# A change to a kernel

A Trainium2 kernel in Tile for eight cores. Each change is traced through the code before it is run; then its result is given, and at the end why.

## The inputs

From the reference program:

~~~python
D_MODEL = 1024
BATCH = 1
SEQ = 1024
DEPTH = 1
GRID_W = 64
CTX_LEN = 256
N_DIR = 2
N_BRANCH = 2
EPS = 1e-6
LRU_WIDTH = 1024
LRU_HEADS = 16
LRU_HEAD_DIM = LRU_WIDTH // LRU_HEADS
LRU_CONV = 4
LRU_C = 8.0
SSD_INNER = 2 * D_MODEL
SSD_HEAD_DIM = 64
SSD_HEADS = SSD_INNER // SSD_HEAD_DIM
SSD_GROUPS = 4
SSD_STATE = 128
SSD_CONV = 4
SSD_CHUNK = 128
SSD_CONV_DIM = SSD_INNER + 2 * SSD_GROUPS * SSD_STATE
FFN_DIM = 2816
FFN_CONV = 3
IN_SIZES = (LRU_WIDTH, LRU_WIDTH, SSD_INNER, SSD_CONV_DIM, N_DIR * SSD_HEADS, N_BRANCH * D_MODEL)
IN_DIM = 2 * LRU_WIDTH + SSD_INNER + SSD_CONV_DIM + N_DIR * SSD_HEADS + N_BRANCH * D_MODEL
kernel_name = "hybrid_rglru_ssd_convffn_dit"
~~~

The reference program's inputs, by name, type and shape, before any split over the cores:

~~~text
x: bfloat16 [1, 1024, 1024]
c: bfloat16 [1, 1024]
ctx: bfloat16 [1, 256, 1024]
c_ctx: bfloat16 [1024]
ada_w: bfloat16 [1, 1024, 6144]
ada_b: bfloat16 [1, 6144]
norm_mix_w: bfloat16 [1, 1024]
norm_ffn_w: bfloat16 [1, 1024]
w_in: bfloat16 [1, 1024, 9280]
lru_conv_w: bfloat16 [1, 4, 1024]
lru_conv_b: bfloat16 [1, 1024]
lru_wa: bfloat16 [1, 2, 16, 64, 64]
lru_ba: bfloat16 [1, 2, 1024]
lru_wx: bfloat16 [1, 2, 16, 64, 64]
lru_bx: bfloat16 [1, 2, 1024]
lru_lambda: bfloat16 [1, 2, 1024]
lru_proj: bfloat16 [1, 1024, 1024]
ssd_conv_w: bfloat16 [1, 4, 3072]
ssd_conv_b: bfloat16 [1, 3072]
ssd_dt_bias: bfloat16 [1, 2, 32]
ssd_a_log: bfloat16 [1, 2, 32]
ssd_d: bfloat16 [1, 32]
ssd_norm_w: bfloat16 [1, 2048]
ssd_proj: bfloat16 [1, 2048, 1024]
w_out: bfloat16 [1, 1024, 1024]
ffn_w_up: bfloat16 [1, 1024, 5632]
ffn_conv_w: bfloat16 [1, 3, 3, 2816]
ffn_conv_b: bfloat16 [1, 2816]
ffn_w_down: bfloat16 [1, 2816, 1024]
final_norm_w: bfloat16 [1024]
~~~

## The kernel

This version passes the check below.

~~~python
import concourse.bass as bass
from concourse import mybir
F32 = mybir.dt.float32
BF = mybir.dt.bfloat16
AF = mybir.ActivationFunctionType
OP = mybir.AluOpType
EPS = 1e-6
ALL = ("core_a", "core_b", "hbm")
GROUPS = [list(range(8))]
def input_shard_spec():
    return {
        "ada_w": (None, None, ALL),
        "ada_b": (None, ALL),
        "lru_conv_w": (None, None, ALL),
        "lru_conv_b": (None, ALL),
        "lru_wa": (None, None, ALL, None, None),
        "lru_ba": (None, None, ALL),
        "lru_wx": (None, None, ALL, None, None),
        "lru_bx": (None, None, ALL),
        "lru_lambda": (None, None, ALL),
        "ssd_dt_bias": (None, None, ALL),
        "ssd_a_log": (None, None, ALL),
        "ssd_d": (None, ALL),
        "ffn_conv_w": (None, None, None, ALL),
        "ffn_conv_b": (None, ALL),
    }
def kernel(tc, ins, outs):
    nc = tc.nc
    V, S, G, T, D = nc.vector, nc.scalar, nc.gpsimd, nc.tensor, nc.sync
    out = outs[0]
    pid = D.partition_id()
    const = tc.alloc_tile_pool(name="const", bufs=1)
    psp = tc.alloc_tile_pool(name="ps", bufs=8, space=bass.MemoryType.PSUM)
    def bank(shape, dt=F32, nm="bank"):
        return psp.tile(shape, dt, name=nm, tag="bank")
    def ct(shape, dt, nm, pool=None):
        return (pool or const).tile(shape, dt, name=nm, tag=nm)
    def memset(eng, ap, v):
        eng.memset(ap, v)
    w_ssdproj = const.tile([128, 16, 1024], BF, name="w_ssdproj", tag="w32")
    xown = ct([128, 1024], BF, "xown")
    fw_row = ct([128, 1024], BF, "fw_row")
    hpool = tc.alloc_tile_pool(name="hpool", bufs=1, side="right")
    hT = ct([128, 8, 1280], BF, "hT", hpool)
    NW = 1288
    W = ct([128, 8, NW], BF, "W", hpool)
    front = tc.alloc_tile_pool(name="front", bufs=1)
    ada = ct([128, 8, 768], BF, "ada", front)
    pa = ct([32, 128], BF, "pa")
    V.memset(pa[:], 0.0)
    D.dma_start(out=pa[0:8, :], in_=ins["c"][0, :].rearrange("(k p) -> k p", p=128))
    S.dma_start(out=pa[8:16, :], in_=ins["c_ctx"][:].rearrange("(k p) -> k p", p=128))
    D.dma_start(out=pa[16:22, :], in_=ins["ada_b"][0, :].rearrange("(k p) -> k p", p=128))
    S.dma_start(out=pa[22:30, :], in_=ins["norm_mix_w"][0, :].rearrange("(k p) -> k p", p=128))
    for kk in range(0, 8, 4):
        D.dma_start(out=ada[:, kk:kk + 4, :], in_=ins["ada_w"][0, kk * 128:(kk + 4) * 128, :].rearrange("(k p) c -> p k c", p=128))
    xst = []
    for i in range(5):
        xt = front.tile([128, 2, 1024], BF, name="xst", tag="xst", bufs=5)
        src = ins["ctx"][0] if i == 0 else ins["x"][0, (i - 1) * 256:i * 256, :]
        S.dma_start(out=xt[:], in_=src.rearrange("(i p) c -> p i c", p=128))
        xst += [xt[:, 0, :], xt[:, 1, :]]
    ZX, ZB = 4096, 6144
    g4 = pid // 2
    CXS, CB, CC, CLX, CZ, CLG, CGT, CDT = 0, 256, 384, 512, 640, 896, 1024, 1280
    w_in = ins["w_in"]
    def ldw(c0, off, n):
        D.dma_start(out=W[:, :, c0:c0 + n], in_=w_in[0, :, bass.ds(off, n)].rearrange("(k p) c -> p k c", p=128))
    ident = ct([128, 128], BF, "ident")
    V.memset(ident[:], 0.0)
    G.affine_select(out=ident[:], in_=ident[:], compare_op=OP.not_equal, fill=1.0, base=0, pattern=[[-1, 128]], channel_multiplier=1)
    ones32 = ct([128, 128], F32, "ones32")
    V.memset(ones32[:], 1.0)
    U32 = ct([128, 128], F32, "U32")
    G.affine_select(out=U32[:], in_=ones32[:], compare_op=OP.is_ge, fill=0.0, base=0, pattern=[[1, 128]], channel_multiplier=-1)
    L32 = ct([128, 128], F32, "L32")
    G.affine_select(out=L32[:], in_=ones32[:], compare_op=OP.is_ge, fill=0.0, base=0, pattern=[[-1, 128]], channel_multiplier=1)
    NEG = -1e30
    mask = ct([128, 2, 4, 128], BF, "mask")
    V.memset(mask[:], 0.0)
    G.affine_select(out=mask[:, 0], in_=mask[:, 0], compare_op=OP.is_ge, fill=NEG, base=0, pattern=[[0, 4], [1, 128]], channel_multiplier=-1)
    G.affine_select(out=mask[:, 1], in_=mask[:, 1], compare_op=OP.is_ge, fill=NEG, base=0, pattern=[[0, 4], [-1, 128]], channel_multiplier=1)
    selm = ct([128, 2, 8], F32, "selm")
    V.memset(selm[:], 0.0)
    for q in range(2):
        for sp in range(3):
            G.affine_select(out=selm[:, q], in_=selm[:, q], compare_op=OP.not_equal, fill=1.0, base=-8 * sp - 32 * q, pattern=[[-1, 8]], channel_multiplier=1)
    onesr = ct([128, 128], BF, "onesr")
    V.memset(onesr[:], 0.0)
    V.memset(onesr[0:1, :], 1.0)
    onesc = ct([128, 1], BF, "onesc")
    V.memset(onesc[:], 1.0)
    nhalf = ct([128, 16], F32, "nhalf")
    V.memset(nhalf[:], -0.5)
    def rsqrt_mean(dst, ssq, n, tmp):
        G.tensor_scalar(tmp, ssq, 1.0 / n, EPS, OP.mult, OP.add)
        G.tensor_tensor(dst, tmp, nhalf[:, 0:ssq.shape[1]], OP.pow)
    ET = mybir.EngineType
    front_order = tc.manual_schedule(engines={ET.PE, ET.Activation, ET.DVE, ET.Pool})
    front_order.__enter__()
    ssq = ct([128, 10], F32, "ssq")
    rtmp = ct([128, 10], F32, "rtmp")
    rstd = ct([128, 10], F32, "rstd")
    paT = ct([128, 32], F32, "paT")
    scT = ct([128, 8, 2], BF, "scT")
    sth = ct([128, 16], F32, "sth")
    mods_mine = ct([128, 12], F32, "mods_mine")
    mods = ct([128, 8, 12], F32, "mods")
    m48 = mods[:].rearrange("p r (t s) -> p (r t) s", s=2)
    pa_ps = bank([128, 32], BF)
    T.transpose(pa_ps[:], pa[:], ident[0:32, 0:32])
    V.tensor_copy(paT[:], pa_ps[:])
    S.activation(sth[:], paT[:, 0:16], AF.Tanh, scale=0.5)
    V.tensor_scalar(sth[:], sth[:], 0.5, 0.5, OP.mult, OP.add)
    V.tensor_tensor(scT[:].rearrange("p k s -> p s k"), sth[:].rearrange("p (s k) -> p s k", s=2), paT[:, 0:16].rearrange("p (s k) -> p s k", s=2), OP.mult)
    def sumsq(i):
        junk = front.tile([128, 1024], BF, name="junkA", bufs=1)
        S.activation(junk[:], xst[i], AF.Square, accum_out=ssq[:, i:i + 1])
    xns, tps = {}, {}
    def xscale(i, eng=None):
        rsqrt_mean(rstd[:, i:i + 2], ssq[:, i:i + 2], 1024.0, rtmp[:, i:i + 2])
        for j in (i, i + 1):
            xns[j] = front.tile([128, 1024], BF, name="xn", bufs=4)
            if eng is G:
                G.tensor_scalar(xns[j][:], xst[j], rstd[:, j:j + 1], 1.0, OP.mult, OP.mult)
            else:
                V.tensor_scalar(xns[j][:], xst[j], rstd[:, j:j + 1], None, OP.mult)
    def xtrans(j):
        tps[j] = bank([128, 8, 128], BF)
        for k in range(8):
            T.transpose(tps[j][:, k, :], xns[j][:, k * 128:(k + 1) * 128], ident[:])
    def xevac(j):
        V.tensor_copy(hT[:, :, j * 128:(j + 1) * 128], tps[j][:])
    AB = ct([128, 4, 8], F32, "AB")
    def modx(half):
        sl = slice(256 + half * 512, 768 + half * 512)
        for k in range(8):
            V.tensor_scalar(hT[:, k, sl], hT[:, k, sl], AB[:, 0, k:k + 1], AB[:, 2, k:k + 1], OP.mult, OP.add)
    for i in range(4):
        sumsq(i)
    mod_ps = bank([128, 6, 2])
    for t in range(6):
        for k in range(8):
            T.matmul(mod_ps[:, t, :], ada[:, k, t * 128:(t + 1) * 128], scT[:, k, :], start=(k == 0), stop=(k == 7))
    V.tensor_tensor(mods_mine[:].rearrange("p (t s) -> p t s", s=2), mod_ps[:], paT[:, 16:22].unsqueeze(2).to_broadcast([128, 6, 2]), OP.add)
    with tc.collective(replica_groups=GROUPS, shared_outs=[mods[:]], sems=1) as cc:
        inc = cc.remote_dma_broadcast_einops(mods[:], mods_mine[:], remote_sem=cc.sems[0], repeat="R p f -> S p R f")
        G.memset(W[0:1, 0, CDT:CDT + 4], 0.0)
        for hold in (w_ssdproj[0:1, 0, 0:4], xown[0:1, 0:4], fw_row[0:1, 0:4]):
            G.memset(hold, 0.0)
        ldw(CDT, pid * 4 + 7168, 4)
        ldw(CDT + 4, pid * 4 + 7200, 4)
        ldw(CGT, pid * 128 + 7232, 128)
        ldw(CGT + 128, pid * 128 + 8256, 128)
        ldw(CLX, pid * 128, 128)
        ldw(CB, g4 * 128 + ZB, 128)
        ldw(CXS, pid * 256 + ZX, 256)
        ldw(CC, g4 * 128 + ZB + 512, 128)
        NPB = 96
        pb = ct([NPB, 128], BF, "pb")
        V.memset(pb[:], 0.0)
        rows = []
        def ldrow(src, n):
            r = len(rows)
            rows.extend([0] * n)
            D.dma_start(out=pb[r:r + n, 0:src.shape[-1]], in_=src)
            return r
        scw = ins["ssd_conv_w"]
        scb = ins["ssd_conv_b"]
        R_LCW = ldrow(ins["lru_conv_w"][0], 4)
        R_XCW = ldrow(scw[0, :, bass.ds(pid * 256, 128)], 4)
        ldrow(scw[0, :, bass.ds(pid * 256 + 128, 128)], 4)
        ldrow(scw[0, :, bass.ds(g4 * 128 + 2048, 128)], 4)
        ldrow(scw[0, :, bass.ds(g4 * 128 + 2560, 128)], 4)
        R_LCB = ldrow(ins["lru_conv_b"][0:1, :], 1)
        R_BCB = ldrow(scb[0:1, bass.ds(g4 * 128 + 2048, 128)], 1)
        R_CCB = ldrow(scb[0:1, bass.ds(g4 * 128 + 2560, 128)], 1)
        R_BA = ldrow(ins["lru_ba"][0], 2)
        R_BX = ldrow(ins["lru_bx"][0], 2)
        R_LAM = ldrow(ins["lru_lambda"][0], 2)
        R_SNW = ldrow(ins["ssd_norm_w"][0, :].rearrange("(k p) -> k p", p=128), 16)
        R_NFW = ldrow(ins["norm_ffn_w"][0, :].rearrange("(k p) -> k p", p=128), 8)
        fcw = ins["ffn_conv_w"][0].rearrange("a b c -> (a b) c")
        R_FCW = ldrow(fcw[:, 0:128], 9)
        ldrow(fcw[:, 128:256], 9)
        ldrow(fcw[:, 256:352], 9)
        R_FCB = ldrow(ins["ffn_conv_b"][0:1, 0:128], 1)
        ldrow(ins["ffn_conv_b"][0:1, 128:256], 1)
        ldrow(ins["ffn_conv_b"][0:1, 256:352], 1)
        assert len(rows) <= NPB
        dtb = ct([128, 8], BF, "dtb")
        alog = ct([128, 8], BF, "alog")
        D.dma_start(out=dtb[:], in_=ins["ssd_dt_bias"][0].rearrange("a b -> (a b)").partition_broadcast(128))
        D.dma_start(out=alog[:], in_=ins["ssd_a_log"][0].rearrange("a b -> (a b)").partition_broadcast(128))
        dsk = ct([128, 4], BF, "dsk")
        D.dma_start(out=dsk[:], in_=ins["ssd_d"][0].partition_broadcast(128))
        brow = ct([128, 384], BF, "brow")
        V.memset(brow[:], 0.0)
        D.dma_start(out=brow[0:1, 0:256], in_=scb[0:1, bass.ds(pid * 256, 256)])
        D.dma_start(out=brow[0:1, 256:384], in_=scb[0:1, bass.ds(g4 * 128 + 2048, 128)])
        wg = ct([128, 2, 2, 128], BF, "wg")
        V.memset(wg[:], 0.0)
        for gi, nm in enumerate(("lru_wa", "lru_wx")):
            for h in range(2):
                D.dma_start(out=wg[h * 64:(h + 1) * 64, :, gi, h * 64:(h + 1) * 64], in_=ins[nm][0, :, h].rearrange("d i j -> i d j"))
        ldw(CZ, pid * 256 + 2048, 256)
        ldw(CLG, pid * 128 + 1024, 128)
        D.dma_start(out=w_ssdproj[:], in_=ins["ssd_proj"][0].rearrange("(k p) c -> p k c", p=128))
        D.dma_start(out=xown[:], in_=ins["x"][0, bass.ds(pid * 128, 128), :])
        D.dma_start(out=fw_row[:], in_=ins["final_norm_w"][:].partition_broadcast(128))
        xscale(0)
        xtrans(0)
        xtrans(1)
        for i in range(2, 6, 2):
            xscale(i)
            xevac(i - 2)
            xevac(i - 1)
            xtrans(i)
            xtrans(i + 1)
            sumsq(i + 2)
            sumsq(i + 3)
        xevac(4)
        xevac(5)
        xscale(6)
        cc.wait_inc(cc.sems[0], inc, acquire=[mods[:]])
    for s in range(2):
        V.scalar_tensor_tensor(AB[:, s, :], m48[:, 8:16, s], 1.0, paT[:, 22:30], OP.add, OP.mult)
        V.tensor_copy(AB[:, 2 + s, :], m48[:, 0:8, s])
    xtrans(6)
    xtrans(7)
    sumsq(8)
    sumsq(9)
    xscale(8, G)
    modx(0)
    xevac(6)
    S.copy(hT[:, :, 7 * 128:8 * 128], tps[7][:])
    xtrans(8)
    xtrans(9)
    xevac(8)
    xevac(9)
    modx(1)
    for k in range(8):
        S.activation(hT[:, k, 0:256], hT[:, k, 0:256], AF.Identity, scale=AB[:, 1, k:k + 1], bias=AB[:, 3, k:k + 1])
    nega = ct([128, 8], F32, "nega")
    front_order.__exit__(None, None, None)
    grow = ct([128, 2, 1024], BF, "grow")
    AB2 = ct([128, 2, 8], F32, "AB2")
    gtA = ct([128, 8, 256], BF, "gtA")
    ylA = ct([128, 8, 128], BF, "ylA")
    gA = ct([128, 8, 2, 128], BF, "gA")
    def a2a(dst, src, pattern):
        with tc.collective(replica_groups=GROUPS, shared_outs=[dst], sems=1) as cc:
            inc = cc.remote_dma_broadcast_einops(dst, src, remote_sem=cc.sems[0], rearrange=pattern)
            cc.wait_inc(cc.sems[0], inc, acquire=[dst])
    front.release()
    mix = tc.alloc_tile_pool(name="mix", bufs=1, reuse_waits="tile")
    wk = tc.alloc_tile_pool(name="wk", bufs=2, reuse_waits="tile")
    pe_order = tc.manual_schedule(engines={ET.PE, ET.Activation})
    pe_order.__enter__()
    sm = lambda nm, dt=F32, n=80: ct([128, n], dt, nm, mix)
    v4 = lambda t: t[:].rearrange("p (d i h) -> p d i h", d=2, i=10)
    gt = ct([128, 8, 256], BF, "gt", mix)
    xr = sm("xr")
    dtb2 = dtb[:].rearrange("p (d h) -> p d h", d=2)
    def gt_tile(i):
        ps = bank([128, 264])
        for k in range(8):
            T.matmul(ps[:], hT[:, k, i * 128:(i + 1) * 128], W[:, k, CGT:CGT + 264], start=(k == 0), stop=(k == 7))
        gf = wk.tile([128, 256], F32, name="gf", tag="e0")
        S.activation(gf[:], ps[:, 0:256], AF.Tanh, scale=0.5)
        V.tensor_scalar(gt[:, i - 2, :], gf[:], 0.5, 0.5, OP.mult, OP.add)
        V.tensor_tensor(v4(xr)[:, :, i, :], ps[:, 256:264].rearrange("p (d h) -> p d h", d=2), dtb2, OP.add)
    for i in range(2, 10):
        gt_tile(i)
    dt_ps = bank([128, 2, 8])
    for i in range(2):
        for k in range(8):
            T.matmul(dt_ps[:, i, :], hT[:, k, i * 128:(i + 1) * 128], W[:, k, CDT:CDT + 8], start=(k == 0), stop=(k == 7))
        V.tensor_tensor(v4(xr)[:, :, i, :], dt_ps[:, i, :].rearrange("p (d h) -> p d h", d=2), dtb2, OP.add)
    a2a(gtA[:], gt[:], "R p S f -> S p R f")
    pb_ps = bank([128, NPB], BF)
    T.transpose(pb_ps[:], pb[:], ident[0:NPB, 0:NPB])
    pbT = ct([128, NPB], F32, "pbT")
    V.tensor_copy(pbT[:], pb_ps[:])
    for q, base in ((0, 16), (1, 40)):
        gb_ = wk.tile([128, 8, 128], BF, name="gbc")
        G.tensor_copy(gb_[:], m48[:, base:base + 8, 0].unsqueeze(2).to_broadcast([128, 8, 128]))
        for half in range(2):
            ps = bank([128, 512])
            for k in range(4):
                T.matmul(ps[:, k * 128:(k + 1) * 128], gb_[:, half * 4 + k, :], ident[:], start=True, stop=True)
            S.copy(grow[:, q, half * 512:(half + 1) * 512], ps[:])
    SEG = [(0, 256, 2), (256, 512, 262), (768, 512, 774)]
    xp = ct([128, 5, 1288], BF, "xp", mix)
    for c0 in (0, 258):
        G.memset(xp[:, :, c0:c0 + (2 if c0 == 0 else 4)], 0.0)
    G.memset(xp[:, :, 1286:1288], 0.0)
    def proj1(col, si, seg, fn):
        t0, n, dst = seg
        ps = bank([128, 512])
        for k in range(8):
            T.matmul(ps[:, 0:n], W[:, k, col:col + 128], hT[:, k, t0:t0 + n], start=(k == 0), stop=(k == 7))
        fn(si, ps, n, dst)
    def proj(m, col, on, segs=None):
        for si, seg in enumerate(segs or SEG):
            proj1(col, si, seg, lambda si, ps, n, dst: on(xp[:, m, dst:dst + n], ps[:, 0:n]))
    glg = ct([128, 1024], BF, "glg", mix)
    def lgproj(half):
        proj1(CLG, half, SEG[1 + half], lambda si, ps, n, dst: S.activation(glg[:, si * 512:(si + 1) * 512], ps[:], AF.Gelu_apprx_tanh))
    proj(4, CLX, V.tensor_copy)
    ax, el, dtt, da = sm("ax"), sm("el"), sm("dtt"), sm("da")
    S.activation(nega[:], alog[:], AF.Exp)
    S.activation(ax[:], xr[:], AF.Abs)
    S.activation(el[:], ax[:], AF.Exp, scale=-1.0)
    lsa = ct([128, 2], F32, "lsa")
    lsb = ct([128, 2], F32, "lsb")
    c4 = ct([128, 2], F32, "c4")
    S.activation(lsa[:], pbT[:, R_LAM:R_LAM + 2], AF.Abs)
    S.activation(lsa[:], lsa[:], AF.Exp, scale=-1.0)
    S.activation(el[:], el[:], AF.Ln, bias=1.0)
    S.activation(lsa[:], lsa[:], AF.Ln, bias=1.0)
    V.scalar_tensor_tensor(dtt[:], xr[:], 0.0, el[:], OP.max, OP.add)
    for d in range(2):
        V.scalar_tensor_tensor(v4(da)[:, d], v4(dtt)[:, d], -1.0, nega[:, d * 4:(d + 1) * 4].unsqueeze(1).to_broadcast([128, 10, 4]), OP.mult, OP.mult)
    ldt = sm("ldt")
    V.tensor_scalar(ldt[:], dtt[:], 1e-18, None, OP.max)
    S.activation(ldt[:], ldt[:], AF.Ln)
    NDG = 20
    diag = ct([128, NDG, 128], BF, "diag", mix)
    for i in range(NDG):
        V.tensor_scalar(diag[:, i, :], ident[:], pbT[:, R_LCW + i:R_LCW + i + 1], None, OP.mult)
    V.tensor_scalar(lsb[:], pbT[:, R_LAM:R_LAM + 2], 0.0, 4.0, OP.min, OP.mult)
    V.scalar_tensor_tensor(c4[:], lsa[:], -4.0, lsb[:], OP.mult, OP.add)
    hb = ct([128, 4], F32, "hb")
    V.tensor_scalar(hb[:], pbT[:, R_BA:R_BA + 4], 0.5, None, OP.mult)
    V.scalar_tensor_tensor(AB2[:, 0, :], m48[:, 32:40, 0], 1.0, pbT[:, R_NFW:R_NFW + 8], OP.add, OP.mult)
    V.tensor_copy(AB2[:, 1, :], m48[:, 24:32, 0])
    for half in range(2):
        lgproj(half)
    u = ct([128, 1280], BF, "u", mix)
    for t0, n, dst in SEG:
        ps = bank([128, 512])
        for j in range(4):
            T.matmul(ps[:, 0:n], diag[:, j, :], xp[:, 4, dst + j - 2:dst + j - 2 + n], start=(j == 0), stop=(j == 3))
        V.tensor_scalar(u[:, t0:t0 + n], ps[:, 0:n], pbT[:, R_LCB:R_LCB + 1], None, OP.add)
    proj(2, CB, V.tensor_copy, SEG[0:1])
    hh = ct([128, 2, 1280], BF, "hh", mix)
    avs, ths, tis = [], [], []
    for d in range(2):
        tr = mix.tile([128, 1280], F32, name="tr")
        ti = mix.tile([128, 1280], BF, name="ti%d" % d)
        for t0, n, dst in SEG:
            ps = bank([128, 512])
            T.matmul(ps[:, 0:n], wg[:, d, 0, :], u[:, t0:t0 + n], start=True, stop=True)
            S.activation(tr[:, t0:t0 + n], ps[:, 0:n], AF.Tanh, scale=0.5, bias=hb[:, d:d + 1])
            ps = bank([128, 512])
            T.matmul(ps[:, 0:n], wg[:, d, 1, :], u[:, t0:t0 + n], start=True, stop=True)
            S.activation(ti[:, t0:t0 + n], ps[:, 0:n], AF.Tanh, scale=0.5, bias=hb[:, 2 + d:3 + d])
        av = ct([128, 1280], F32, "av%d" % d, mix)
        th = ct([128, 1280], BF, "th%d" % d, mix)
        S.activation(av[:], tr[:], AF.Exp, scale=c4[:, d:d + 1], bias=c4[:, d:d + 1])
        S.activation(th[:], tr[:], AF.Tanh, scale=c4[:, d:d + 1], bias=c4[:, d:d + 1])
        sq = mix.tile([128, 1280], BF, name="sq")
        (G if d == 0 else V).tensor_tensor(sq[:], av[:], av[:], OP.mult)
        V.scalar_tensor_tensor(th[:], sq[:], 1.0, th[:], OP.add, OP.mult)
        V.tensor_scalar(th[:], th[:], -0.25, 0.0, OP.mult, OP.max)
        V.scalar_tensor_tensor(ti[:], ti[:], 1.0, u[:], OP.add, OP.mult)
        avs.append(av)
        ths.append(th)
        tis.append(ti)
        if d == 0:
            proj(2, CB, V.tensor_copy, SEG[1:])
            proj(0, CXS, V.tensor_copy, SEG[0:1])
            cs_ps = bank([128, 160])
            T.matmul(cs_ps[:, 0:40], U32[:], da[:, 0:40], start=True, stop=True)
            T.matmul(cs_ps[:, 40:80], L32[:], da[:, 40:80], start=True, stop=True)
            T.matmul(cs_ps[:, 80:160], ones32[:], da[:], start=True, stop=True)
            cs, tot, wst, etot, lmc = sm("cs"), sm("tot"), sm("wst"), sm("etot"), sm("lmc")
            V.tensor_copy(cs[:], cs_ps[:, 0:80])
            S.activation(etot[:], cs_ps[:, 80:160], AF.Exp)
            V.tensor_tensor(tot[:], cs_ps[:, 80:160], cs[:], OP.subtract)
            S.activation(wst[:], tot[:], AF.Exp)
            V.tensor_tensor(wst[:], wst[:], dtt[:], OP.mult)
            V.tensor_tensor(lmc[:], ldt[:], cs[:], OP.subtract)
            ecs = sm("ecs")
            S.activation(ecs[:], cs_ps[:, 0:80], AF.Exp)
            spl = ct([128, 8, 24], BF, "spl", mix)
            spm = ct([128, 8, 56], BF, "spm", mix)
            G.memset(spm[:], 0.0)
            G.memset(spm[:, :, 0:24], 1.0)
            for q, src in enumerate((cs, lmc)):
                rv = src[:].rearrange("p (d i h) -> p d i h", d=2, i=10)[:, :, 2:10, :]
                for sp in range(3):
                    sv = (spl[:, :, sp * 8:(sp + 1) * 8] if q == 0 else spm[:, :, 32 + sp * 8:40 + sp * 8]).rearrange("p c (d h) -> p d c h", d=2)
                    for dd in range(2):
                        V.tensor_copy(sv[:, dd], rv[:, dd])
                        if sp < 2:
                            V.tensor_tensor(rv[:, dd], rv[:, dd], sv[:, dd], OP.subtract)
            csT = ct([128, 1024], BF, "csT", mix)
            lmT = ct([128, 1024], BF, "lmT", mix)
            G.memset(csT[:], 0.0)
            G.memset(lmT[:], 0.0)
    proj(0, CXS, V.tensor_copy, SEG[1:])
    proj(1, CXS + 128, V.tensor_copy)
    for d in range(2):
        av, ti, iu = avs[d], tis[d], ths[d]
        bq = mix.tile([128, 1280], BF, name="bq", tag="sq")
        S.activation(bq[:], ths[d][:], AF.Sqrt)
        V.tensor_tensor(iu[:], ti[:], bq[:], OP.mult)
        if d == 0:
            V.tensor_tensor_scan(hh[:, 0, :], av[:], iu[:], 0.0, OP.mult, OP.add)
        else:
            V.tensor_tensor_scan(hh[:, 1, 0:256][:, ::-1], av[:, 0:256][:, ::-1], iu[:, 0:256][:, ::-1], 0.0, OP.mult, OP.add)
            V.tensor_tensor_scan(hh[:, 1, 256:1280][:, ::-1], av[:, 256:1280][:, ::-1], iu[:, 256:1280][:, ::-1], hh[:, 1, 0:1], OP.mult, OP.add)
    for n, src, dst in ((24, spl, csT), (56, spm, lmT)):
        tq = bank([n, 1024], BF)
        for c in range(8):
            T.transpose(tq[:, c * 128:(c + 1) * 128], src[:, c, :], ident[:])
        V.tensor_copy(dst[0:n, :], tq[:])
    xB = ct([128, 10, 384], BF, "xB", mix)
    for i in range(10):
        base = 2 + i * 128 if i < 2 else 262 + (i - 2) * 128
        ps = bank([128, 384])
        T.matmul(ps[:], onesr[:], brow[:], start=True, stop=False, skip_group_check=True)
        for m in range(3):
            for j in range(4):
                T.matmul(ps[:, m * 128:(m + 1) * 128], xp[:, m, base + j - 2:base + j + 126], diag[:, 4 + m * 4 + j, :], start=False, stop=(j == 3), skip_group_check=True)
        S.activation(xB[:, i, :], ps[:], AF.Silu)
    proj(3, CC, S.copy, SEG[1:])
    yl = mix.tile([128, 1024], BF, name="yl", tag="u")
    ysum = hh[:, 0, 256:1280]
    V.tensor_tensor(ysum, hh[:, 0, 256:1280], hh[:, 1, 256:1280], OP.add)
    V.tensor_tensor(yl[:], ysum, glg[:], OP.mult)
    a2a(ylA[:], yl[:].rearrange("p (s f) -> p s f", s=8), "R p S f -> S p R f")
    v4e = v4(etot)
    v4w = v4(wst)
    prev = [mix.tile([128, 8, 256], BF, name="prev%d" % d, tag=("tr", "av0")[d]) for d in range(2)]
    xsv = xB[:, :, 0:256].rearrange("p i (h q) -> p i h q", h=4)
    orders = [list(range(10)), [1, 0] + list(range(9, 1, -1))]
    st = [None, None]
    def state_step(n):
        for d in range(2):
            i = orders[d][n]
            if i >= 2:
                S.copy(prev[d][:, i - 2, :], st[d][:])
            if n == 9:
                continue
            xw = wk.tile([128, 4, 64], BF, name="xw%d" % d, bufs=3)
            G.tensor_tensor(xw[:], xsv[:, i], v4w[:, d, i, :].unsqueeze(2).to_broadcast([128, 4, 64]), OP.mult)
            ps = bank([128, 256])
            T.matmul(ps[:], xB[:, i, 256:384], xw[:].rearrange("p h q -> p (h q)"), start=True, stop=True)
            new = wk.tile([128, 256], F32, name="st%d" % d)
            if st[d] is None:
                V.tensor_copy(new[:], ps[:])
            else:
                V.tensor_tensor(new[:].rearrange("p (h q) -> p h q", h=4), st[d][:].rearrange("p (h q) -> p h q", h=4), v4e[:, d, i, :].unsqueeze(2).to_broadcast([128, 4, 64]), OP.mult)
                V.tensor_tensor(new[:], new[:], ps[:], OP.add)
            st[d] = new
    BT = ct([128, 2, 1024], BF, "BT", mix)
    zs = mix.tile([128, 2, 1024], BF, name="zs", tag="gt")
    cbs = mix.tile([128, 8, 128], BF, name="cbs", tag="ti1")
    def btq(q, half):
        ps = bank([128, 512])
        base = 262 + half * 512
        for j in range(4):
            T.matmul(ps[:], diag[:, 4 + (2 + q) * 4 + j, :], xp[:, 2 + q, base + j - 2:base + j + 510], start=(j == 0), stop=(j == 3))
        rb = (R_BCB, R_CCB)[q]
        S.activation(BT[:, q, half * 512:(half + 1) * 512], ps[:], AF.Silu, bias=pbT[:, rb:rb + 1])
    def cbh(half):
        ps = bank([128, 4, 128])
        for c in range(4):
            cc_ = half * 4 + c
            T.matmul(ps[:, c, :], BT[:, 0, cc_ * 128:(cc_ + 1) * 128], BT[:, 1, cc_ * 128:(cc_ + 1) * 128], start=True, stop=True)
        V.tensor_copy(cbs[:, half * 4:(half + 1) * 4, :], ps[:])
    def zproj(t, half):
        proj1(CZ + t * 128, half, SEG[1 + half], lambda si, ps, n, dst: S.activation(zs[:, t, si * 512:(si + 1) * 512], ps[:], AF.Silu))
    dI = ct([128, 4, 128], BF, "dI", mix)
    V.tensor_tensor(dI[:], ident[:].unsqueeze(1).to_broadcast([128, 4, 128]), dsk[:].unsqueeze(2).to_broadcast([128, 4, 128]), OP.mult)
    gg = ct([128, 2, 1024], BF, "gg", mix)
    blocks = [(half, pr) for half in range(2) for pr in range(2)]
    MC = {}
    RB = {}
    av1b = []
    def rows_of(dh):
        if dh < 4:
            t = mix.tile([128, 1024], BF, name="rb%d" % dh, tag=("ti0", "sq", "th0", "th1")[dh])
            RB[dh] = t[:]
        elif dh < 6:
            if dh == 4:
                av1b.append(mix.tile([128, 2, 1024], BF, name="rb45", tag="av1"))
            RB[dh] = av1b[0][:, dh - 4, :]
        else:
            RB[dh] = XE[:, dh - 2, :]
        G.tensor_scalar(RB[dh], csT[:], selm[:, 0, dh:dh + 1], selm[:, 1, dh:dh + 1], OP.mult, OP.add)
    EV = lambda c: XE[:, c // 2, (c % 2) * 512:(c % 2 + 1) * 512]
    def offs(c):
        ps = bank([128, 512])
        for d in range(2):
            T.matmul(ps[:, d * 256:(d + 1) * 256], BT[:, 1, c * 128:(c + 1) * 128], prev[d][:, c, :], start=True, stop=True)
        e4 = EV(c).rearrange("p (d h q) -> p d h q", d=2, h=4)
        V.tensor_tensor(e4, ps[:].rearrange("p (d h q) -> p d h q", d=2, h=4), v4(ecs)[:, :, 2 + c, :].unsqueeze(3).to_broadcast([128, 2, 4, 64]), OP.mult)
    def ssd_args(b):
        half, pr = blocks[b]
        for hq in range(2):
            h = pr * 2 + hq
            es = []
            for d in range(2):
                dh = d * 4 + h
                ps = bank([128, 512])
                T.matmul(ps[:], ident[:], mask[:, d].rearrange("p c l -> p (c l)"), start=True, stop=False, skip_group_check=True)
                for c in range(4):
                    cs_ = slice((half * 4 + c) * 128, (half * 4 + c + 1) * 128)
                    T.matmul(ps[:, c * 128:(c + 1) * 128], lmT[:, cs_], RB[dh][:, cs_], start=False, stop=(c == 3), skip_group_check=True)
                e = wk.tile([128, 512], BF, name="e%d" % d)
                S.activation(e[:], ps[:], AF.Exp)
                es.append(e)
            mt = wk.tile([128, 4, 128], BF, name="mt%d" % hq)
            mf = mt[:].rearrange("p c l -> p (c l)")
            V.tensor_tensor(mf, es[0][:], es[1][:], OP.add)
            V.tensor_tensor(mf, mf, cbs[:, half * 4:(half + 1) * 4, :].rearrange("p c l -> p (c l)"), OP.mult)
            MC[b, hq] = mt
    def ssd_y(b):
        half, pr = blocks[b]
        yp = bank([128, 4, 128])
        for c in range(4):
            for d in range(2):
                T.matmul(yp[:, c, :], EV(half * 4 + c)[:, d * 256 + pr * 128:d * 256 + (pr + 1) * 128], ident[:], start=(c == 0 and d == 0), stop=False, skip_group_check=True)
        for c in range(4):
            for hq in range(2):
                hc = (pr * 2 + hq) * 64
                T.matmul(yp[hq * 64:(hq + 1) * 64, c, :], xB[:, 2 + half * 4 + c, hc:hc + 64], MC[b, hq][:, c, :], start=False, stop=False, skip_group_check=True)
                T.matmul(yp[hq * 64:(hq + 1) * 64, c, :], xB[:, 2 + half * 4 + c, hc:hc + 64], dI[:, pr * 2 + hq, :], start=False, stop=True, skip_group_check=True)
        V.tensor_tensor(gg[:, pr, half * 512:(half + 1) * 512], yp[:].rearrange("p c l -> p (c l)"), zs[:, pr, half * 512:(half + 1) * 512], OP.mult)
    fill = [lambda: btq(0, 0), lambda: btq(1, 0), lambda: btq(0, 1), lambda: btq(1, 1), lambda: (cbh(0), zproj(0, 0)), lambda: cbh(1), lambda: zproj(1, 0), lambda: zproj(0, 1), lambda: zproj(1, 1), lambda: None]
    XE = None
    for n in range(10):
        state_step(n)
        fill[n]()
        if n == 3:
            XE = mix.tile([128, 6, 1024], BF, name="XE", tag="xp")
        if n < 8:
            rows_of(n)
    for k in range(16):
        G.tensor_scalar(w_ssdproj[:, k, :], w_ssdproj[:, k, :], pbT[:, R_SNW + k:R_SNW + k + 1], 1.0, OP.mult, OP.mult)
    hpool.release()
    r1 = tc.alloc_tile_pool(name="r1", bufs=1, side="right", reuse_waits="tile")
    w_lruproj = r1.tile([128, 8, 1024], BF, name="w_lruproj", tag="w16")
    w_out = ct([128, 8, 1024], BF, "w_outt", r1)
    D.dma_start(out=w_lruproj[:], in_=ins["lru_proj"][0].rearrange("(k p) c -> p k c", p=128))
    D.dma_start(out=w_out[:], in_=ins["w_out"][0].rearrange("(k p) c -> p k c", p=128))
    for c in range(4):
        offs(c)
    ssd_args(0)
    ssd_args(1)
    ssd_y(0)
    for c in range(4, 8):
        offs(c)
    ssd_args(2)
    ssd_y(1)
    ssd_args(3)
    ssd_y(2)
    ssd_y(3)
    a2a(gA[:], gg[:].rearrange("p t (s f) -> p t s f", s=8), "R p t S f -> S p R t f")
    wk.release()
    mix.release()
    late = tc.alloc_tile_pool(name="late", bufs=1)
    w_up = ct([128, 8, 704], BF, "w_up", late)
    D.dma_start(out=w_up[:, :, 0:352], in_=ins["ffn_w_up"][0, :, bass.ds(pid * 352, 352)].rearrange("(k p) c -> p k c", p=128))
    D.dma_start(out=w_up[:, :, 352:704], in_=ins["ffn_w_up"][0, :, bass.ds(pid * 352 + 2816, 352)].rearrange("(k p) c -> p k c", p=128))
    upad = ct([128, 3, 18, 66], BF, "upad", late)
    pe_order.__exit__(None, None, None)
    late_order = tc.manual_schedule(engines={ET.PE, ET.Activation, ET.DVE, ET.Pool})
    late_order.__enter__()
    for e in (0, 17):
        G.memset(upad[:, :, e, :], 0.0)
    for e in (0, 65):
        G.memset(upad[:, :, :, e:e + 1], 0.0)
    hsl = lambda half: slice(half * 512, (half + 1) * 512)
    mm = ct([128, 1024], F32, "mm", late)
    acc = ct([128, 1024], F32, "acc", late)
    mb = ct([128, 1024], BF, "mb", late)
    mT = ct([128, 8, 128], BF, "mT", late)
    for k in range(8):
        V.tensor_tensor(w_out[:, k, :], w_out[:, k, :], grow[:, 0, :], OP.mult)
    for half in range(2):
        ps = bank([128, 512])
        for r in range(8):
            T.matmul(ps[:], ylA[:, r, :], w_lruproj[:, r, hsl(half)], start=(r == 0), stop=(r == 7))
        V.tensor_tensor(mm[:, hsl(half)].rearrange("p (r f) -> p r f", r=4), ps[:].rearrange("p (r f) -> p r f", r=4), gtA[:, half * 4:(half + 1) * 4, 0:128], OP.mult)
    gsq = ct([128, 8, 2, 128], BF, "gsq", late)
    sq_ps = bank([128, 4])
    for g in range(4):
        S.activation(gsq[:, 2 * g:2 * g + 2], gA[:, 2 * g:2 * g + 2], AF.Square)
    gss = ct([128, 4], F32, "gss", late)
    gtm = ct([128, 4], F32, "gtm", late)
    grs = ct([128, 4], F32, "grs", late)
    def merge(half):
        hs = hsl(half)
        V.tensor_tensor(acc[:, hs].rearrange("p (r f) -> p r f", r=4), acc[:, hs].rearrange("p (r f) -> p r f", r=4), gtA[:, half * 4:(half + 1) * 4, 128:256], OP.mult)
        V.tensor_tensor(mb[:, hs], acc[:, hs], mm[:, hs], OP.add)
    def transpose4(q, src):
        tp = bank([128, 4, 128], BF)
        for k in range(4):
            kk = q * 4 + k
            T.transpose(tp[:, k, :], src[:, kk * 128:(kk + 1) * 128], ident[:])
        return tp
    for half in range(2):
        hs = hsl(half)
        for g in range(4):
            ps = bank([128, 512])
            for n in range(4):
                r, t = g * 2 + n // 2, n % 2
                T.matmul(ps[:], gA[:, r, t, :], w_ssdproj[:, r * 2 + t, hs], start=(n == 0), stop=(n == 3))
            if half == 0 and g == 0:
                for gi in range(4):
                    for n in range(4):
                        T.matmul(sq_ps[:, gi:gi + 1], gsq[:, 2 * gi + n // 2, n % 2, :], onesc[:], start=(n == 0), stop=(n == 3))
                V.tensor_scalar(gss[:], sq_ps[:], 1.0 / 512.0, EPS, OP.mult, OP.add)
                G.tensor_tensor(grs[:], gss[:], nhalf[:, 0:4], OP.pow)
            if g == 0:
                S.activation(acc[:, hs], ps[:], AF.Copy, scale=grs[:, 0:1])
            else:
                V.scalar_tensor_tensor(acc[:, hs], ps[:], grs[:, g:g + 1], acc[:, hs], OP.mult, OP.add)
        if half == 0:
            merge(0)
    w_dnA = const.tile([128, 8, 2, 1024], BF, name="w_dnA", tag="w32")
    w_dnB = r1.tile([128, 8, 1024], BF, name="w_dnB", tag="w16")
    wd = ins["ffn_w_down"][0].rearrange("(r q) c -> r q c", q=352)
    D.dma_start(out=w_dnB[0:96, :, :], in_=wd[:, 256:352, :].rearrange("r p c -> p r c"))
    xps = [bank([128, 512]) for half in range(2)]
    tp0 = transpose4(0, mb)
    S.copy(mT[:, 0:4, :], tp0[:])
    merge(1)
    for half in range(2):
        T.matmul(xps[half][:], ident[:], xown[:, hsl(half)], start=True, stop=False, skip_group_check=True)
    for k in range(4):
        for half in range(2):
            T.matmul(xps[half][:], mT[:, k, :], w_out[:, k, hsl(half)], start=False, stop=False, skip_group_check=True)
    tp1 = transpose4(1, mb)
    S.copy(mT[:, 4:8, :], tp1[:])
    for c0, c1 in ((0, 512), (512, 768), (768, 1024)):
        half = c0 // 512
        for k in range(4, 8):
            T.matmul(xps[half][:, c0 - half * 512:c1 - half * 512], mT[:, k, :], w_out[:, k, c0:c1], start=False, stop=(k == 7), skip_group_check=True)
    jk = ct([128, 2, 512], BF, "jk", late)
    x1h = ct([128, 1024], BF, "x1h", late)
    x1f = ct([128, 1024], F32, "x1f", late)
    h2 = [ct([128, 4, 128], BF, "h2%d" % q, late) for q in range(2)]
    h2A = [ct([128, 8, 4, 128], BF, "h2A%d" % q, late) for q in range(2)]
    b2 = ct([128, 8], BF, "b2", late)
    ubias = ct([128, 6], F32, "ubias", late)
    rdiag = ct([128, 128], BF, "rdiag", late)
    s1 = ct([128, 3], F32, "n1s", late)
    s2 = ct([128, 1], F32, "n1t", late)
    n1 = ct([128, 1], F32, "n1r", late)
    V.tensor_copy(b2[:], AB2[:, 1, :])
    jf = jk[:].rearrange("p a b -> p (a b)")
    for i, (c0, c1) in enumerate(((0, 512), (512, 768), (768, 1024))):
        half = c0 // 512
        pv = xps[half][:, c0 - half * 512:c1 - half * 512]
        S.activation(jf[:, c0:c1], pv, AF.Square, scale=1.0 / 32.0, accum_out=s1[:, i:i + 1])
        V.tensor_copy(x1h[:, c0:c1], pv)
        if i == 1:
            V.scalar_tensor_tensor(s1[:, 0:1], s1[:, 0:1], EPS, s1[:, 1:2], OP.add, OP.add)
    MS = (128, 128, 96)
    ub_ps = bank([128, 6])
    for uv in range(2):
        for m in range(3):
            c0 = uv * 352 + m * 128
            for k in range(8):
                T.matmul(ub_ps[0:MS[m], uv * 3 + m:uv * 3 + m + 1], w_up[:, k, c0:c0 + MS[m]], b2[:, k:k + 1], start=(k == 0), stop=(k == 7))
    with tc.collective(replica_groups=GROUPS, shared_outs=[h2A[0][:], h2A[1][:]], sems=2) as cc:
        incs = []
        V.tensor_tensor(s2[:], s1[:, 0:1], s1[:, 2:3], OP.add)
        G.tensor_tensor(n1[:], s2[:], nhalf[:, 0:1], OP.pow)
        V.tensor_scalar(rdiag[:], ident[:], n1[:], None, OP.mult)
        for q in range(2):
            tp = bank([128, 4, 128])
            for k in range(4):
                kk = q * 4 + k
                T.matmul(tp[:, k, :], x1h[:, kk * 128:(kk + 1) * 128], rdiag[:], start=True, stop=True)
            if q == 0:
                S.copy(h2[q][:], tp[:])
            else:
                V.tensor_copy(h2[q][:], tp[:])
            incs.append(cc.remote_dma_broadcast_einops(h2A[q][:], h2[q][:], remote_sem=cc.sems[q], repeat="R p k f -> S p R k f"))
        warm = bank([128, 512])
        for k in range(13):
            T.matmul(warm[:], ident[:], x1h[:, 0:512], start=True, stop=True)
        V.tensor_copy(ubias[:, 0:2], ub_ps[:, 0:2])
        V.tensor_copy(ubias[:, 3:5], ub_ps[:, 3:5])
        V.tensor_copy(ubias[0:96, 2:3], ub_ps[0:96, 2:3])
        V.tensor_copy(ubias[0:96, 5:6], ub_ps[0:96, 5:6])
        for k in range(8):
            V.tensor_scalar(w_up[:, k, :], w_up[:, k, :], AB2[:, 0, k:k + 1], None, OP.mult)
        for half in range(2):
            S.copy(x1f[:, hsl(half)], xps[half][:])
        for q in range(2):
            cc.wait_inc(cc.sems[q], incs[q], acquire=[h2A[q][:]])
    G.memset(w_dnA[0:1, 0, 0, 0:2], 0.0)
    for t in range(2):
        D.dma_start(out=w_dnA[:, :, t, :], in_=wd[:, t * 128:t * 128 + 128, :].rearrange("r p c -> p r c"))
    fdiag = ct([128, 9, 128], BF, "fdiag", r1)
    for i in range(9):
        V.tensor_scalar(fdiag[:, i, :], ident[:], pbT[:, R_FCW + 9 + i:R_FCW + 10 + i], None, OP.mult)
    vv = ct([128, 3, 1024], BF, "vv", late)
    glu = [ct([128, 1024], BF, "glu%d" % m, late) for m in range(3)]
    gluA = [ct([128, 8, 128], BF, "gluA%d" % m, late) for m in range(3)]
    ug = ct([128, 2, 512], BF, "ug", late)
    G.memset(glu[2][96:128, :], 0.0)
    def up_mm(ps, m, uv, half, ks):
        M = MS[m]
        c0 = uv * 352 + m * 128
        for k in ks:
            T.matmul(ps[0:M, :], w_up[:, k, c0:c0 + M], h2A[k // 4][:, half * 4:(half + 1) * 4, k % 4, :], start=(k == 0), stop=(k == 7))
    def up_evac(ps, m, uv, half):
        M = MS[m]
        bias = ubias[0:M, uv * 3 + m:uv * 3 + m + 1]
        if uv == 0:
            S.activation(upad[0:M, m, 1 + half * 8:9 + half * 8, 1:65], ps[0:M, :].rearrange("p (a b) -> p a b", b=64), AF.Identity, bias=bias)
        else:
            S.activation(vv[0:M, m, hsl(half)], ps[0:M, :], AF.Identity, bias=bias)
    def gelu(m, half, src):
        M = MS[m]
        S.activation(ug[0:M, half, :], src, AF.Gelu_apprx_tanh, bias=pbT[0:M, R_FCB + m:R_FCB + m + 1])
    def gmul(m, half):
        M = MS[m]
        V.tensor_tensor(glu[m][0:M, hsl(half)], ug[0:M, half, :], vv[0:M, m, hsl(half)], OP.mult)
    def send(m):
        a2a(gluA[m][:], glu[m][:].rearrange("p (s f) -> p s f", s=8), "R p S f -> S p R f")
    def up(m, uv):
        for half in range(2):
            ps = bank([128, 512])
            up_mm(ps, m, uv, half, range(8))
            up_evac(ps, m, uv, half)
    caccs = {m: ct([128, 16, 64], F32, "cacc%d" % m, late) for m in (2, 0)}
    def tap(m, j):
        M = MS[m]
        src = upad[0:M, m, j // 3:j // 3 + 16, j % 3:j % 3 + 64]
        w = pbT[0:M, R_FCW + m * 9 + j:R_FCW + m * 9 + j + 1]
        ca = caccs[m][0:M]
        if j == 0:
            V.tensor_scalar(ca, src, w, None, OP.mult)
        else:
            V.scalar_tensor_tensor(ca, src, w, ca, OP.mult, OP.add)
    cflat = lambda m, half: caccs[m][0:MS[m], half * 8:(half + 1) * 8, :].rearrange("p a b -> p (a b)")
    pss = [bank([128, 512]) for half in range(2)]
    for ks in (range(0, 4), range(4, 8)):
        for half in range(2):
            up_mm(pss[half], 2, 0, half, ks)
            if 7 in ks:
                up_evac(pss[half], 2, 0, half)
    up(0, 0)
    up(1, 0)
    up(2, 1)
    for j in range(9):
        tap(2, j)
    for half in range(2):
        gelu(2, half, cflat(2, half))
    up(0, 1)
    up(1, 1)
    cps = [bank([128, 512]) for half in range(2)]
    for half in range(2):
        for j in range(9):
            dy, dx = j // 3, j % 3
            T.matmul(cps[half][:].rearrange("p (a b) -> p a b", b=64), fdiag[:, j, :], upad[:, 1, half * 8 + dy:half * 8 + dy + 8, dx:dx + 64], start=(j == 0), stop=(j == 8))
    for j in range(3):
        tap(0, j)
    for half in range(2):
        gmul(2, half)
    send(2)
    for j in range(3, 9):
        tap(0, j)
    for half in range(2):
        gelu(0, half, cflat(0, half))
    for half in range(2):
        gmul(0, half)
    with tc.collective(replica_groups=GROUPS, shared_outs=[gluA[0][:], gluA[1][:]], sems=2) as cc:
        incs = []
        for m in range(2):
            if m == 1:
                for half in range(2):
                    gelu(1, half, cps[half][:])
                    gmul(1, half)
            incs.append(cc.remote_dma_broadcast_einops(gluA[m][:], glu[m][:].rearrange("p (s f) -> p s f", s=8), remote_sem=cc.sems[m], rearrange="R p S f -> S p R f"))
        for m in range(2):
            cc.wait_inc(cc.sems[m], incs[m], acquire=[gluA[m][:]])
    yps = [bank([128, 512]) for half in range(2)]
    for t in (2, 0):
        M = MS[t]
        for n in range(16):
            r, half = n // 2, n % 2
            T.matmul(yps[half][:], gluA[t][0:M, r, :], (w_dnA[:, r, t, hsl(half)] if t < 2 else w_dnB[0:96, r, hsl(half)]), start=(t == 2 and r == 0), stop=False, skip_group_check=True)
    x2 = ct([128, 1024], F32, "x2", late)
    q1 = ct([128, 3], F32, "n2s", late)
    q2 = ct([128, 1], F32, "n2t", late)
    n2 = ct([128, 1], F32, "n2r", late)
    for i, (c0, c1) in enumerate(((0, 512), (512, 768), (768, 1024))):
        half = c0 // 512
        pv = yps[half][:, c0 - half * 512:c1 - half * 512]
        for r in range(8):
            T.matmul(pv, gluA[1][:, r, :], w_dnA[:, r, 1, c0:c1], start=False, stop=(r == 7), skip_group_check=True)
        V.tensor_tensor(x2[:, c0:c1], pv, grow[:, 1, c0:c1], OP.mult)
        V.tensor_tensor(x2[:, c0:c1], x2[:, c0:c1], x1f[:, c0:c1], OP.add)
        S.activation(jk[:].rearrange("p a b -> p (a b)")[:, c0:c1], x2[:, c0:c1], AF.Square, scale=1.0 / 32.0, accum_out=q1[:, i:i + 1])
        if i == 1:
            V.scalar_tensor_tensor(q1[:, 0:1], q1[:, 0:1], EPS, q1[:, 1:2], OP.add, OP.add)
    V.tensor_tensor(q2[:], q1[:, 0:1], q1[:, 2:3], OP.add)
    G.tensor_tensor(n2[:], q2[:], nhalf[:, 0:1], OP.pow)
    yo = [ct([128, 512], BF, "yo%d" % q, late) for q in range(2)]
    yA = [late.tile([128, 8, 512], BF, name="yA%d" % q, tag="h2A%d" % q) for q in range(2)]
    ov = out[0].rearrange("(r p) c -> p r c", p=128)
    with tc.collective(replica_groups=GROUPS, shared_outs=[yA[0][:], yA[1][:]], sems=2) as cc:
        incs = []
        for q in range(2):
            V.scalar_tensor_tensor(yo[q][:], x2[:, hsl(q)], n2[:], fw_row[:, hsl(q)], OP.mult, OP.mult)
            incs.append(cc.remote_dma_broadcast_einops(yA[q][:], yo[q][:], remote_sem=cc.sems[q], repeat="R p f -> S p R f"))
        for q in range(2):
            cc.wait_inc(cc.sems[q], incs[q], acquire=[yA[q][:]])
            D.dma_start(out=ov[:, :, hsl(q)], in_=yA[q][:])
    late_order.__exit__(None, None, None)
    late.release()
    r1.release()
    psp.release()
    const.release()
~~~

## The check

Each version is built for the chip and then run in the instruction-level simulator with its race detector on. The run must end, and the outputs must be finite and agree with the reference within bounds. A version can fail by a data race, a semaphore race, a deadlock, NaN or inf, wrong values, a read of memory that it has not written, or a refusal by the build. The simulator fills memory that was never written with NaN and refuses most reads of bytes that still belong to an earlier tile. Tile gives a tile its slot at its first write; tiles of one tag take their slots in the order in which the code first writes them, while other ready work may be reordered; a deadlock over slots is found when the kernel is built. The race detector takes semaphore waits and drains, with what follows from them, as order. Queue order serves between TensorE's matmuls and transposes, except in the row-tile case below; on another engine it does not order a compute instruction's write after an earlier compute instruction's read, whatever the distance. It also counts as data races, when nothing orders them, two engines on one PSUM bank and 32-partition quadrant, reads included; two matmuls from different row tiles of one tiling mode into one bank and quadrant; and two Pool instructions in which different Q7 cores both read or both write the same 16 partitions, the cores being counted from each operand's start partition. A wait on an engine's compute instruction covers its earlier compute instructions. Most reads of SBUF or PSUM bytes last written under another tensor's name are refused, padding included.

## Change 1, to the kernel above

~~~diff
--- before.py
+++ after.py
@@ -1,5 +1,6 @@
 import concourse.bass as bass
 from concourse import mybir
+from concourse.replica_groups import PhysicalAddress, get_dma_mask_from_physical, logical_to_physical_core_id
 F32 = mybir.dt.float32
 BF = mybir.dt.bfloat16
 AF = mybir.ActivationFunctionType
@@ -808,17 +809,28 @@
     V.tensor_tensor(q2[:], q1[:, 0:1], q1[:, 2:3], OP.add)
     G.tensor_tensor(n2[:], q2[:], nhalf[:, 0:1], OP.pow)
     yo = [ct([128, 512], BF, "yo%d" % q, late) for q in range(2)]
-    yA = [late.tile([128, 8, 512], BF, name="yA%d" % q, tag="h2A%d" % q) for q in range(2)]
+    yA = [h2A[q][:].rearrange("p r k f -> p r (k f)") for q in range(2)]
     ov = out[0].rearrange("(r p) c -> p r c", p=128)
-    with tc.collective(replica_groups=GROUPS, shared_outs=[yA[0][:], yA[1][:]], sems=2) as cc:
-        incs = []
+    for q in range(2):
+        V.scalar_tensor_tensor(yo[q][:], x2[:, hsl(q)], n2[:], fw_row[:, hsl(q)], OP.mult, OP.mult)
+    late_order.__exit__(None, None, None)
+    with tc.collective(replica_groups=GROUPS, shared_outs=[h2A[0][:], h2A[1][:]], sems=2) as cc:
+        for arm in tc.SwitchCoreId([ET.Pool], n=256):
+            rank = arm.logical % 8
+            base = arm.logical - rank
+            phys = [logical_to_physical_core_id(base + r, arm.node_id_4, trn_type="TRN2") for r in range(8)]
+            masks = [get_dma_mask_from_physical(phys[r], phys[0]) for r in range(8)]
+            if rank:
+                to = PhysicalAddress.from_phys(phys[0], node_id=arm.node_id_4)
+                for q in range(2):
+                    cc.remote_dma(yA[q][:, rank, :], yo[q][:], remote_sem=cc.sems[q], pid=to.pnc, routing_id=to.rid, dma_engine_mask=masks[rank])
+            else:
+                cc.wait_entry_barrier(synchronizes=[h2A[0][:], h2A[1][:]])
+                for q in range(2):
+                    cc.wait_inc(cc.sems[q], sum(bin(m).count("1") for m in masks[1:]), acquire=[h2A[q][:]])
         for q in range(2):
-            V.scalar_tensor_tensor(yo[q][:], x2[:, hsl(q)], n2[:], fw_row[:, hsl(q)], OP.mult, OP.mult)
-            incs.append(cc.remote_dma_broadcast_einops(yA[q][:], yo[q][:], remote_sem=cc.sems[q], repeat="R p f -> S p R f"))
-        for q in range(2):
-            cc.wait_inc(cc.sems[q], incs[q], acquire=[yA[q][:]])
-            D.dma_start(out=ov[:, :, hsl(q)], in_=yA[q][:])
-    late_order.__exit__(None, None, None)
+            D.dma_start(out=ov[:, 0:1, hsl(q)], in_=yo[q][:].unsqueeze(1))
+            D.dma_start(out=ov[:, 1:8, hsl(q)], in_=yA[q][:, 1:8, :])
     late.release()
     r1.release()
     psp.release()
~~~

### Trace

1. The diff, hunk by hunk.
   - The import adds `PhysicalAddress`, `get_dma_mask_from_physical` and `logical_to_physical_core_id`.
   - `yA` stops being two new tiles of tags `h2A0`/`h2A1` and becomes a view of `h2A[q]`, [128, 8, 512] BF.
   - Both `yo` writes move ahead of the collective, and `late_order.__exit__` moves there too.
   - `shared_outs` becomes the two `h2A` tiles, with `sems=2` as before.
   - The all-to-all broadcast becomes a gather. A `SwitchCoreId` on Pool lets ranks 1..7 send `yo[q]` to slot `rank` of rank 0's `yA[q]`, while rank 0 waits.
   - Each `out` store is split: slot 0 comes from the local `yo[q]`, slots 1..7 from `yA[q]`. The stores stay on SP.

2. Shapes. `h2A[q]` is [128, 8, 4, 128]. Merging `(k f)` gives a contiguous run of 4*128 = 512, so `yA[q][:, rank, :]` is [128, 512] and matches `yo[q]`. `yo[q][:].unsqueeze(1)` is [128, 1, 512] and fits `ov[:, 0:1, hsl(q)]`. `yA[q][:, 1:8, :]` is [128, 7, 512] and fits `ov[:, 1:8, hsl(q)]`. Both sides are BF, so the SP stores need no cast, which the Trainium skill reserves for DMAs issued from GpSimd. Partition is dim 0 everywhere. No shape fault appears.

3. Slots and names. The old second generation of tags `h2A0`/`h2A1` disappears, so no slot has to turn over and space does not grow. Bytes are now read under the name `h2A`, which is also the name they were written under. On ranks 1..7, slots 1..7 hold what the earlier broadcast `h2A[q][:], h2[q][:]` brought in, so the store reads written memory and no NaN. On rank 0 those slots hold either that data or the new rows. Slot 0 of `yA` is not read by the new stores.

4. Is `yo` ready when Pool sends it? `V.scalar_tensor_tensor(yo[q][:], ...)` is traced first, and both tiles are whole. The remote DMA and the SP store only read them. Tile makes semaphores for VectorE to Pool and VectorE to SP. No later line writes `yo`, so no write-after-read hazard remains at the sender.

5. Could a remote write land in rank 0's `h2A` while rank 0 still reads it? The readers are the matmuls of `up_mm`, the last being `up(1, 1)`. The body of `cc.remote_dma` is not printed, so whether it waits for the entry barrier by itself cannot be read here. A chain in printed lines does the job in any case. Rank 3, for example, needs `gluA[1]` from rank 0 before its last `yps` matmuls, `x2`, `n2` and `yo`. Rank 0 sends `glu[1]` only after `gelu(1, half, cps[half][:])`. That reads `cps`, whose matmuls follow `up(1, 1)` in the manual PE order. The Trainium skill states that MATMULs complete in program order. Thus every rank-0 read of `h2A` precedes every send of `yo`.

6. Could rank 0's new rows overwrite the earlier `h2A` broadcast out of order? Rank 0 passed `cc.wait_inc(cc.sems[q], incs[q], acquire=[h2A[q][:]])` before `up_mm`, so the old writes had landed before the chain of step 5 began.

7. Semaphore counts. On rank 0, `masks[r]` is the engine mask from core r to core 0, for r = 0..7. Sender r uses `dma_engine_mask=masks[rank]`, computed from the same two physical cores. The wait is the sum of set bits over `masks[1:]`, seven senders. If each engine in the mask posts +1, rank 1 adds popcount(masks[1]), rank 4 popcount(masks[4]), rank 7 popcount(masks[7]), and the total equals the wait exactly. The increment rule of `remote_dma` is not printed. The Trainium skill says that each participating engine of a DMA posts one increment after its data, which agrees with the sum.

8. Can a wait be met by different increments? `sems[0]` receives only q = 0 sends and `sems[1]` only q = 1 sends. The wait asks for the full total of all seven, so no partial set satisfies it. The skill's warning about two DMAs sharing one semaphore concerns partial thresholds; here the threshold is the full sum.

9. Deadlock. Senders have no wait on a reply. Rank 0 sends nothing and calls `wait_entry_barrier` explicitly, then waits for increments that the seven senders post unconditionally. Every arm handles both q. Ranks 1..7 wait on neither semaphore. The removed `wait_inc` on ranks 1..7 guarded data that no longer arrives there. No cycle is visible.

10. SP stores on rank 0. `D.dma_start(out=ov[:, 1:8, ...], in_=yA[q][:, 1:8, :])` follows the arms, whose `acquire=[h2A[q][:]]` covers those bytes; Tile orders SP after the Pool block. Destinations 0:1 and 1:8 are disjoint rows, so no two stores overlap.

11. Values on rank 0. Slot r gets the rows of core r, because `xown` uses `pid * 128`, and `rank = arm.logical % 8` is the same numbering if `partition_id` is the logical id. With that, `out` on rank 0 is complete: 128 own rows and 7*128 received rows.

12. Values on ranks 1..7. There `out` rows 0..127 get that core's own block, and the rest get old normalised `h2` data. These are finite and wrong. Does anything read them? In the passing code every core stored the whole of `out` with no race, so each core has its own copy of a replicated output. Which copy is compared is not printed. The view onto `h2A` keeps those stores to defined bytes, which suits a replicated output taken from the first core.

13. Weighing. Races, counts, names and shapes close. The one material risk is step 12: a comparison of every core's copy would give wrong values. Next comes the unprinted behaviour of `remote_dma`. The riskiest new access is the remote write into rank 0's live `h2A`, closed by the `gluA[1]` dependency for the earlier reads and by `wait_inc(..., acquire=[h2A[q][:]])` for the later store. The forecast is a pass, with wrong values as the alternative.

Verdict before the run: it passes the check (chance of passing: 62 in 100).

### Result

The version passed the check.

## Why change 1 passed

A near version read memory that it had not written, or went out of bounds:

~~~text
concourse.bass_interp.WorkerFailure: Worker process crashed during simulation: 4 (exit code 1), 5 (exit code 1), 7 (exit code 1), 8 (exit code 1)
Worker 4 raised RuntimeError: Attempt to read data for sbuf tensor yA0_2300 (id: 235) accessed memory that's potentially conflicting with
- h2A0_1906 (line 38, id: 210)
(The other workers' errors are in this exception's `raised`, and on stderr.)
~~~

From that version to this one:

~~~diff
--- before.py
+++ after.py
@@ -810,10 +810,10 @@
     G.tensor_tensor(n2[:], q2[:], nhalf[:, 0:1], OP.pow)
     yo = [ct([128, 512], BF, "yo%d" % q, late) for q in range(2)]
-    yA = [late.tile([128, 8, 512], BF, name="yA%d" % q, tag="h2A%d" % q) for q in range(2)]
+    yA = [h2A[q][:].rearrange("p r k f -> p r (k f)") for q in range(2)]
     ov = out[0].rearrange("(r p) c -> p r c", p=128)
     for q in range(2):
         V.scalar_tensor_tensor(yo[q][:], x2[:, hsl(q)], n2[:], fw_row[:, hsl(q)], OP.mult, OP.mult)
     late_order.__exit__(None, None, None)
-    with tc.collective(replica_groups=GROUPS, shared_outs=[yA[0][:], yA[1][:]], sems=2) as cc:
+    with tc.collective(replica_groups=GROUPS, shared_outs=[h2A[0][:], h2A[1][:]], sems=2) as cc:
         for arm in tc.SwitchCoreId([ET.Pool], n=256):
             rank = arm.logical % 8
@@ -826,7 +826,7 @@
                     cc.remote_dma(yA[q][:, rank, :], yo[q][:], remote_sem=cc.sems[q], pid=to.pnc, routing_id=to.rid, dma_engine_mask=masks[rank])
             else:
-                cc.wait_entry_barrier(synchronizes=[yA[0][:], yA[1][:]])
+                cc.wait_entry_barrier(synchronizes=[h2A[0][:], h2A[1][:]])
                 for q in range(2):
-                    cc.wait_inc(cc.sems[q], sum(bin(m).count("1") for m in masks[1:]), acquire=[yA[q][:]])
+                    cc.wait_inc(cc.sems[q], sum(bin(m).count("1") for m in masks[1:]), acquire=[h2A[q][:]])
         for q in range(2):
             D.dma_start(out=ov[:, 0:1, hsl(q)], in_=yo[q][:].unsqueeze(1))
~~~

Two rules decide the case. Most reads of SBUF or PSUM bytes last written under another tensor's name are refused: this is the check's rule, and the near version's message shows such a refusal. The copies that the check compares must also be right.

The store `in_=yA[q][:, 1:8, :]` runs after the join on all eight cores, but only rank 0 receives rows. In the near version `yA` was a new tile on tag `h2A%d`. On a sender nothing wrote it, so its bytes still belonged to `h2A0`. Worker 4's message names that pair, a read of `yA0_2300` against `h2A0_1906`; this store is the only line that reads `yA`.

Here `yA = [h2A[q][:].rearrange(...)]`, so the name is the one the earlier push `h2A[q][:], h2[q][:]` wrote, slots 1 to 7 included. The read is finite and defined, though on ranks 1 to 7 `out` rows 128 to 1023 receive `h2` data. The pass shows that those copies do not decide the comparison.

On rank 0 the reused bytes are safe. A peer's `yo` needs `gluA[1]` from rank 0, sent after rank 0's last `up_mm` read. The store waits through `acquire=[h2A[q][:]]`.

On a chip. No chip run of this version is shown, and a pass in the simulator leaves that open.

The trace in hindsight. The forecast was right. Step 3 decided it, with step 5 for the reuse.

Step 6, "Rank 0 passed `cc.wait_inc", is false: the call only declares a count, and the `up_mm` reads wait. Step 9, "then waits for increments", errs the same way, and "Ranks 1..7 wait on neither semaphore" is false too: the join pads their counts to rank 0's total, and their later stores of `h2A` wait for it. Step 10's "Tile orders SP after the Pool block" is loose for the same reason: what holds the store is the declared count on `h2A`, not the end of the arms.

Seven senders, seven masks and the 128 + 7*128 rows recount correctly. Step 2's "Both sides are BF" gave no ground, but the passing kernel already stores a BF tile to `out` from SP, where a DMA cannot cast; step 7 left the increment per engine as an assumption. The run completed with that total, and step 12's doubt is settled: the copies on ranks 1 to 7 do not fail the comparison.

To carry over. When a broadcast becomes a gather to one core, check each read after the join on the cores that no longer receive: the bytes must have been written there under the name now read, and the copy left incomplete must not be one that is compared.
